# A change to a kernel

A Trainium2 kernel in raw Bass. Each change is traced through the code before it is run; then its result is given, and at the end why.

## The inputs

From the reference program:

~~~python
D_MODEL = 2048
BATCH = 1
SEQ = 256
DEPTH = 1
A_HEADS = 16
A_KV_HEADS = 4
A_HEAD_DIM = 64
A_GROUP = A_HEADS // A_KV_HEADS
WINDOW = 128
A_BLOCK = 128
A_Q_WIDTH = A_HEADS * A_HEAD_DIM
A_KV_WIDTH = A_KV_HEADS * A_HEAD_DIM
N_BUCKETS = 32
MAX_DISTANCE = 128
B_HEADS = 4
B_KEY_DIM = 128
B_VAL_DIM = 256
B_QK_WIDTH = B_HEADS * B_KEY_DIM
B_V_WIDTH = B_HEADS * B_VAL_DIM
B_GATE_RANK = 16
B_GATE_TAU = 16.0
B_CHUNK = 64
D_FF = -(-(8 * D_MODEL) // (3 * 256)) * 256
EPS = 1e-6
NEG_INF = -1e30
IN_SPLITS = (A_Q_WIDTH, A_KV_WIDTH, A_KV_WIDTH,
             B_QK_WIDTH, B_QK_WIDTH, B_V_WIDTH, B_GATE_RANK, B_V_WIDTH,
             D_MODEL, D_MODEL)
IN_WIDTH = sum(IN_SPLITS)
CHUNK = 64
Q_BLOCK = 128
ROPE_THETA = 500000.0
N_MEM = 256
MLA_HEADS = 8
MLA_NOPE = 128
MLA_ROPE = 64
MLA_V = 128
MLA_Q_LORA = 512
MLA_KV_LORA = 256
DSA_HEADS = 8
DSA_HEAD_DIM = 128
DSA_ROT = DSA_HEAD_DIM // 4
IDX_HEADS = 16
IDX_DIM = 64
IDX_ROT = IDX_DIM // 4
TOPK_MAX = 256
X_HEADS = 4
def setup_inputs(seed=0):
    out = dict(first_inputs(seed))
    for name, value in second_inputs(seed + 1).items():
        if name != "x":
            out[name + "_2"] = value
    return out
def setup_inputs(seed=0):
    import zlib
    import numpy as np
    out = dict(_drawn_inputs(seed))
    spreads = {}
    factors = {'sinks': 4.952,
     'gla_norm_g': 3.458,
     'g_cq_2': 8.0,
     'g_ckv_2': 8.0,
     'g_cross_2': 8.0,
     'g_mem_2': 8.0,
     'g_mlp_2': 9.563,
     'g_final_2': 7.934}
    for name, (base, spread) in spreads.items():
        noise = np.random.default_rng([zlib.crc32(name.encode()), seed]).standard_normal(out[name].shape)
        drawn = base * np.exp(spread * noise) if base else spread * noise
        out[name] = __import__('jax').numpy.asarray(drawn.astype(out[name].dtype))
    for name, factor in factors.items():
        out[name] = (out[name] * factor).astype(out[name].dtype)
    return out
~~~

## The kernel

This version passes the check below. Parts that the changes do not touch are left out, as marked.

~~~python
from contextlib import ExitStack
import numpy as np
import concourse.bass as bass
from concourse import mybir
F32 = mybir.dt.float32
F32R = mybir.dt.float32r
I32 = mybir.dt.int32
ALU = mybir.AluOpType
ACT = mybir.ActivationFunctionType
X = mybir.AxisListType.X
P = 128
SEQ, D = 256, 2048
# ... lines 13 to 20 left out
A_HEADS, A_KV, A_DIM = 16, 4, 64
G_HEADS, G_KEY, G_VAL, G_RANK, CHUNK = 4, 128, 256, 16, 64
M_HEADS, M_NOPE, M_ROPE, M_VAL = 8, 128, 64, 128
S_HEADS, S_DIM, S_ROT = 8, 128, 32
I_HEADS, I_DIM, I_ROT = 16, 64, 16
# ... lines 26 to 30 left out
C_HEADS, C_DIM = 4, 128
# ... lines 32 to 39 left out
C_IDENT, C_TRI, C_REST, C_CAUSAL, C_ZERO, C_CMASK, C_IND, C_FREQ, C_HOT = 0, 128, 256, 384, 512, 640, 768, 770, 802
C_BIASW = 384
BIAS_PIECES = 4
BIAS_HEADS = 16 // BIAS_PIECES
# ... lines 44 to 47 left out
    same = s // CHUNK == t // CHUNK
# ... lines 49 to 54 left out
    half = M_ROPE // 2
# ... lines 56 to 60 left out
    seen = (dist >= 0) & (dist < 128)
# ... lines 62 to 67 left out
TRANSPOSES = {
}
def xp(name, src, col, width, n, dst, idx, mode):
    TRANSPOSES[name] = (src, col, width, n, dst, idx, mode)
# ... lines 72 to 95 stand in the diff
    xp(f"sk{j}", "dsa", 1024 + 512 * j, 128, 4, "skT", 4 * j, "dve")
    xp(f"s{j}", "dsa", 512 * j, 128, 4, "xT", 8 + 4 * j, "split")
xp("ck", "ckv", 0, 128, 4, "ckT", 0, "act")
xp("cqq", "cqo", 0, 128, 4, "cqT", 0, "dve")
for name, src, i0 in (("hid0", "hb0", 0), ("glu6", "hb0", 20), ("glu5", "hb0", 16), ("relu6", "hb1", 20),
                      ("relu4", "hb1", 12)):
# ... lines 102 to 105 left out
    for kind, heads in (("A", A_HEADS), ("M", M_HEADS), ("S", S_HEADS), ("C", C_HEADS)):
# ... lines 107 to 110 left out
GROUPS = attention_groups()
GROUP0 = {k: [g[0] for g in GROUPS].index(k) for k in "AMSC"}
NGROUPS = {k: sum(g[0] == k for g in GROUPS) for k in "AMSC"}
def attention_slots(kind):
    a, n = GROUP0[kind], NGROUPS[kind]
    slots = []
    for j in range(n + 2):
        slot = [("scores", a + j)] if j < n else []
        if 0 <= j - 1 < n:
            slot.append(("probs_T", a + j - 1))
        if 0 <= j - 2 < n:
            slot.append(("output", a + j - 2))
        slots.append(slot)
    return slots
NORM_OF = {"w_k_cross_2": 0, "w_v_cross_2": 0, "w_in": 1, "w_ffn_gate": 2, "w_ffn_up": 2, "w_in_2": 4, "w_q_cross_2": 5,
           "w_up_2": 6}
def make_block(w, k0, kc, c0, n, lhs, l0, evac, arg=0, needs=()):
    return dict(w=w, k0=k0, kc=kc, c0=c0, n=n, lhs=lhs, l0=l0, evac=evac, arg=arg, needs=needs, norm=NORM_OF.get(w))
# ... lines 129 to 133 left out
def both(name):
    return [("T", name, t) for t in range(NT)]
def weave(dense, slots, every):
    out, slots, n = [], list(slots), 0
# ... lines 138 to 163 left out
def schedule():
    S = []
# ... lines 166 to 168 left out
        T = [("T", f"mem{j}", t) for j in range(4)]
# ... lines 170 to 188 left out
    for j in range(4):
# ... lines 190 to 196 stand in the diff
    slots += [[("gla_att", t)] for t in range(NT)]
    slots += [[("gla_out", t, h)] for t in range(NT) for h in (0, 2)]
# ... lines 199 to 230 left out
    for j in range(4):
        dense += block_steps("w_kvb_2", 0, 2, 512 * j, 512, "cT", 4, "mkv", 512 * j, () if j else ("ckv",))
    dense += [("rope", "mq")]
# ... lines 234 to 242 stand in the diff
    S += weave(w(IN2_QD + 2560, 512, "dsa", 2560), [[], [], [], [], both("a0"), both("a1")], 1)
# ... lines 244 to 246 left out
    slots = [both("sq0") + both("sk0")] + [both("sq1") + both("sk1")] + attention_slots("S") + [both("s0"), both("s1")]
# ... lines 248 to 267 left out
    S += [("gain", 7)] + block_steps(*relu(1)) + both("hid0")
# ... lines 269 to 286 left out
def number(steps):
    out, shapes, wrote, seen = [], {}, {}, {}
    c = dict(tile=0, lead=0, block=0, unit=0, split=0, hidden=0, squares=0, root=0, gained=0)
    ahead = 0
    for s in steps:
        kind = s[0]
        at = dict(c, nth=seen.get(kind, 0))
        seen[kind] = at["nth"] + 1
        if kind in ("tile", "part"):
# ... lines 296 to 326 left out
        elif kind in ("rstd", "c_norm", "gla_norm"):
# ... lines 328 to 332 left out
        elif kind in UNIT_STEPS:
            if kind == "probs_T":
                wrote["probs", s[1]] = c["unit"]
            if kind == "T":
                if TRANSPOSES[s[1]][0] == "u":
                    j = TRANSPOSES[s[1]][1] // 512
                    at["gained"] = wrote.get(("gained", j, s[2]))
                    at["norm"] = wrote["norm"]
# ... lines 341 to 347 stand in the diff
            assert c["unit"] % 2 == 0 and c["block"] % 2 == 0, s
# ... lines 349 to 365 left out
def build(nc, t_in, out):
    SCHEDULE, TILES, LAST_UNIT, SHAPES = schedule()
    ctx = ExitStack()
    with ctx:
        def sem(name):
            return ctx.enter_context(nc.semaphore(name))
        base = (nc.sbuf_base + 63) // 64 * 64
        top = [base]
        def put(name, shape, dt=F32, at=None):
# ... lines 375 to 383 left out
        xT = (put("xT_hi", [P, DC, SEQ], F32R), put("xT_lo", [P, DC, SEQ], F32R))
# ... lines 385 to 392 left out
        def arena(name, shape, at, dt=F32):
            return put(name, shape, dt, at=ARENA + int(at * K))
        sigB = put("sigB", [P, NT, D], at=X0)
        sigA = arena("sigA", [P, NT, D], 0)
# ... lines 397 to 400 left out
        qkva = arena("qkva", [P, NT, 1536], 24)
        gla = arena("gla", [P, NT, 2048], 36)
        SH = 52
        mem_sb = arena("mem_sb", [P, NT, D], 24)
        u_x = arena("u_x", [P, NT, D], 24)
# ... lines 406 to 413 stand in the diff
        la = arena("la", [P, NT, 512], SH)
        eb = arena("eb", [P, NT, 512], SH + 4)
        enb = arena("enb", [P, NT, 512], SH + 8)
        kst = arena("kst", [P, NT, 512], SH + 12)
        gqT = arena("gqT", [P, G_HEADS, SEQ], SH + 16)
        gkT = arena("gkT", [P, G_HEADS, SEQ], SH + 20)
        attT = arena("attT", [P, NT, G_HEADS, P], SH + 24)
        state = arena("state", [P, 3, G_HEADS, G_VAL], SH + 28)
        glowT = arena("glowT", [32, 1, SEQ], SH + 40)
        decay = arena("decay", [P, 16], SH + 41)
        yT = (arena("yT_hi", [P, DC, SEQ], SH, F32R), arena("yT_lo", [P, DC, SEQ], SH + 16, F32R))
# ... lines 425 to 428 left out
        sinks_b = arena("sinks_b", [P, A_HEADS], SH2 + 3.125)
        relb = arena("relb", [33, A_HEADS], SH2 + 3.1875)
        brow = arena("brow", [A_HEADS, C_BIASW], SH + 46)
        hT = (arena("hT_hi", [P, 24, SEQ], 0, F32R), arena("hT_lo", [P, 24, SEQ], 24, F32R))
        hb = arena("hb", [P, 2, NT, 512], 48)
        sil = arena("sil", [P, NT, 512], 56)
        u = arena("u", [P, NT, D], 64)
# ... lines 436 to 447 stand in the diff
        mout = arena("mout", [P, NT, 1024], 27)
        mkv = arena("mkv", [P, NT, 2048], 39)
        s2 = arena("s2", [P, 2, 2, 258], 55)
# ... lines 451 to 457 stand in the diff
        gcq = arena("gcq", [P, 768], 101)
# ... lines 459 to 466 left out
        ckT = arena("ckT", [P, C_HEADS, SEQ], 8)
        cqo = arena("cqo", [P, NT, 512], 12)
        cqT = arena("cqT", [P, C_HEADS, SEQ], 16)
        coT = (arena("coT_hi", [P, 4, SEQ], 20, F32R), arena("coT_lo", [P, 4, SEQ], 24, F32R))
        acc = [[ctx.enter_context(nc.psum_tensor(f"acc{p}{t}", [P, 512], F32)) for t in range(NT)] for p in range(2)]
        bank = [ctx.enter_context(nc.psum_tensor(f"unit{i}", [P, 512], F32)) for i in range(2)]
        psS = ctx.enter_context(nc.psum_tensor("psS", [P, 2, 256], F32))
        psO = ctx.enter_context(nc.psum_tensor("psO", [P, 2, 256], F32))
# ... lines 475 to 481 left out
        acc_free = [[sem(f"acc{p}{t}_free") for t in range(NT)] for p in range(2)]
        unit_done = sem("unit_done")
        unit_hi = sem("unit_hi")
        unit_free = [sem(f"unit{i}_free") for i in range(2)]
        sc_done = sem("scores_done")
# ... lines 487 to 498 left out
        ckv_kept, ckv_back = sem("ckv_kept"), sem("ckv_back")
        bias_kept, bias_in = sem("bias_kept"), [sem(f"bias_in{i}") for i in range(BIAS_PIECES)]
# ... lines 501 to 505 left out
        mean_ready, rstd_ready = sem("mean_ready"), sem("rstd_ready")
# ... lines 507 to 518 left out
        angles_ready, trig_ready = sem("angles_ready"), sem("trig_ready")
# ... lines 520 to 525 stand in the diff
                eng.wait_ge(acc0_done, b + 1)
            else:
                eng.wait_ge(tile_done, last_tile + 1)
        def block_read(eng, b, t):
            eng.wait_ge(acc_free[b % 2][t], b // 2 + 1)
# ... lines 531 to 534 left out
        def over_rms(norm, t):
            if norm is None:
                return 1.0
            c = 13 + 2 * t if norm == 4 else 4 * norm + t
            return stat[:, c:c + 1]
# ... lines 540 to 542 left out
        BLOCK = {}
        for s, at in SCHEDULE:
            if s[0] == "evac":
# ... lines 546 to 563 stand in the diff
                return ckv[:, 0, t, i * 128:(i + 1) * 128]
            return SRC[src][:, t, col + i * width:col + (i + 1) * width]
        def heads_view(which, t):
            if which == "idx":
                return idx[:, t, 0:1088].rearrange("p (h d) -> p h d", d=I_DIM), I_ROT // 2
# ... lines 569 to 576 stand in the diff
            scale = {"M": (M_NOPE + M_ROPE) ** -0.5, "S": S_DIM ** -0.5, "C": C_DIM ** -0.5}[kind]
            return s2, p2, pT2, scale, 128
        def values(kind, kt, h):
            if kind == "A":
                return qkva[:, kt, 1280 + (h // 4) * 64:1280 + (h // 4 + 1) * 64]
            if kind == "M":
                return mkv[:, kt, h * 256 + 128:(h + 1) * 256]
# ... lines 584 to 592 stand in the diff
        ident = cst[:, C_IDENT:C_IDENT + P]
# ... lines 594 to 648 left out
        def _(pool):
            steps = [0]
            def after(ins):
                steps[0] += 1
                ins.then_inc(pool_step, 1)
                pool.wait_ge(pool_step, steps[0])
# ... lines 655 to 662 left out
            for t in range(NT):
# ... lines 664 to 669 stand in the diff
                v = stat[:, c0:c0 + n]
# ... lines 671 to 680 stand in the diff
                pool.tensor_tensor(x1, tmp[0], tmp[1], ALU.subtract)
                last = pool.tensor_tensor(x2, tmp[2], tmp[3], ALU.add)
                last.then_inc(roped[which], 1)
                pool.wait_ge(roped[which], t + 1)
            for s, at in SCHEDULE:
# ... lines 686 to 779 left out
                elif s[0] == "c_squares":
# ... lines 781 to 788 stand in the diff
                              "mq": [("mq", 384 * j) for j in range(4)],
# ... lines 790 to 795 left out
        def _(act):
# ... lines 797 to 815 left out
            for s, at in SCHEDULE:
                U, B = at["unit"], at["block"]
# ... lines 818 to 847 left out
                elif s[0] == "T":
                    name, t = s[1], s[2]
                    _, _, w, n, dst, i0, mode = TRANSPOSES[name]
# ... lines 851 to 856 stand in the diff
                        for c in range(i0, i0 + n):
                            ins = act.activation(memT[0][:, c, t * P:(t + 1) * P], bank[U % 2][:, (c - i0) * P:(c - i0 + 1) * P],
# ... lines 859 to 866 stand in the diff
                                       ACT.Copy, scale=scale).then_inc(unit_free[U % 2], 1)
                elif s[0] == "evac":
                    b, what, arg, n = B, s[1]["evac"], s[1]["arg"], s[1]["n"]
                    last = at["tile"] - 1
                    ac = acc[b % 2]
                    if what == "ckv":
                        acc_ready(act, b, 0, last)
                        norm_known(act, 0, 1)
                        act.activation(ckv1[:, arg, 0, :], ac[0][:], ACT.Copy, scale=over_rms(0, 0)).then_inc(
                            acc_free[b % 2][0], 1)
                    elif what in BUF and 0 in s[2]:
                        if what == "gla" and arg == 0:
# ... lines 879 to 886 stand in the diff
                            acc_ready(act, b, t, last)
# ... lines 888 to 890 left out
                            act.activation(obg[:, t, arg:arg + n - skip], ac[t][:, skip:n], ACT.Tanh,
                                           scale=stat[:, 6 + t:7 + t]).then_inc(
                                obg_tanh, 1)
                    elif what in ("silu", "relu2"):
                        for t in range(NT):
                            acc_ready(act, b, t, last)
                            norm_known(act, s[1]["norm"], at["root"])
                            act.activation(sil[:, t, :] if what == "silu" else hb[:, arg, t, :], ac[t][:],
                                           ACT.Silu if what == "silu" else ACT.Relu,
# ... lines 900 to 905 stand in the diff
                                acc_free[b % 2][t], 1)
                elif s[0] == "scores":
                    g = s[1]
                    kind, t, h, nk = GROUPS[g]
                    _, pb, _, _, _ = attention(kind)
# ... lines 911 to 1014 left out
        def _(pe):
# ... lines 1016 to 1030 left out
                if 1 in ts:
                    ins.then_inc(tile_done, 1)
# ... lines 1033 to 1041 stand in the diff
                if src == "mem":
                    pe.wait_ge(mem1_in if t else mem0_in[col // 512], 16)
                elif src == "u":
                    pe.wait_ge(gained, at["gained"] + 1)
                elif name[:3] == "glu":
                    block_read(pe, at["block"] - 1, t)
# ... lines 1048 to 1054 stand in the diff
                    pe.wait_ge(gq_ready if name == "gq" else gk_ready, t + 1)
                elif name[:2] == "ya":
                    pe.wait_ge(out_done, GROUP0["A"] + NGROUPS["A"])
                elif name[:2] == "yb":
                    pe.wait_ge(ob_ready, t + 1)
                elif src == "merged":
                    pe.wait_ge(merged_ready, 2 * (col // 512) + t + 1)
                elif src == "idx":
                    pe.wait_ge(roped["idx"], t + 1)
                elif name in ("cq", "ckv"):
# ... lines 1065 to 1070 stand in the diff
                    pe.wait_ge(roped["mq"], t + 1)
                elif src == "mr":
                    pe.wait_ge(roped["mq"], t + 1)
# ... lines 1074 to 1080 left out
                elif name in ("s0", "s1"):
                    pe.wait_ge(out_done, GROUP0["S"] + NGROUPS["S"])
                elif name == "ck":
                    pe.wait_ge(ckv_back, 16)
                elif name == "cqq":
# ... lines 1086 to 1101 stand in the diff
                    bank_free(U)
                    ps = bank[U % 2]
# ... lines 1104 to 1109 left out
                elif s[0] == "gain_T":
                    pe.wait_ge(ident_in, 16)
                    pe.wait_ge(gain_mem_in, 16)
                    pe.transpose(psO[:, 0, 0:DC], gain_rows[:], ident[0:DC, 0:DC]).then_inc(gain_turned, 1)
                elif s[0] == "T":
# ... lines 1115 to 1121 stand in the diff
                    if g == GROUP0[kind] and kind != "C":
                        units_read(pe, LAST_UNIT[LAST_T[kind], 1])
                    if kind == "C" and (g - GROUP0["C"]) % (C_HEADS // 2) == 0:
# ... lines 1125 to 1141 stand in the diff
                    _, _, pT, _, dv = attention(kind)
                    units_read(pe, LAST_UNIT["probs", g])
# ... lines 1144 to 1149 left out
                    if kind == "S" and g == GROUP0["S"]:
                        for j in range(6):
                            for tt in range(NT):
# ... lines 1153 to 1159 stand in the diff
                    pe.wait_ge(small_in, 16 * 7)
                    pe.wait_ge(const_in, 16)
                    pe.matmul(ps[0:A_HEADS, 0:C_BIASW], relb[0:33, :], cst[0:33, C_HOT:C_HOT + C_BIASW],
                              start=True, stop=True).then_inc(unit_done, 1)
# ... lines 1164 to 1196 left out
                elif s[0] == "gla_out":
# ... lines 1198 to 1211 left out
                    ins.then_inc(unit_done, 1)
                elif s[0] == "idx":
                    t, h = s[1], s[2]
# ... lines 1215 to 1224 stand in the diff
                    U -= 0 if glu else 2
                    def pieces(j, t):
                        return [hb[:, j, t, c * P:(c + 1) * P] for c in range(4)]
                    with pe.Fori(1, n if glu else n // 2) as r:
                        for j in range(2):
                            for k in range(8):
                                dense_tile(T0 + 8 * j + k, j, B // 2 + r, xT, CK * k, CK, 512, k == 0, k == 7, r * 16)
                            for t in range(NT):
                                if j == 0:
                                    pe.wait_ge(unit_free[t], U // 2 + (r - 1 if glu else 2 * r - 1))
                                    if glu:
# ... lines 1236 to 1246 stand in the diff
                        for j in range(2):
                            for k in range(n):
                                if j == 0 and k in (0, n - 2):
                                    for t in range(NT):
                                        pe.wait_ge(unit_free[t], U // 2 - (k == 0))
# ... lines 1252 to 1254 left out
        def _(dve):
            steps = [0]
            def after(ins):
                steps[0] += 1
                ins.then_inc(dve_step, 1)
                dve.wait_ge(dve_step, steps[0])
# ... lines 1261 to 1286 left out
            for s, at in SCHEDULE:
# ... lines 1288 to 1300 left out
                elif s[0] == "rstd":
# ... lines 1302 to 1306 left out
                    if n == 3:
                        after(dve.tensor_tensor_reduce(sums[:, 8, t], sums[:, 8, t], ones, 1.0 / D, 0.0, ALU.mult, ALU.add,
                                                       stat[:, c + 1:c + 2]))
                        ins = dve.scalar_tensor_tensor(out=stat[:, c + 1:c + 2], in0=stat[:, c:c + 1], scalar=EPS,
# ... lines 1311 to 1322 left out
                elif s[0] == "scaled":
# ... lines 1324 to 1332 left out
                    else:
                        dve.wait_ge(gain_in[n], 16)
                        ins = dve.scalar_tensor_tensor(out=u[:, t, c], in0=x_sb[:, t, c], scalar=r, in1=gain[:, c],
                                                       op0=ALU.mult, op1=ALU.mult)
                    ins.then_inc(result_ready[1], 1)
                elif s[0] == "T":
                    name, t = s[1], s[2]
                    _, _, w, n, dst, i0, mode = TRANSPOSES[name]
# ... lines 1341 to 1346 stand in the diff
                            q = slice(t * P, (t + 1) * P)
                            ins = dve.scalar_tensor_tensor(out=memT[1][:, c, q], in0=bank[U % 2][:, (c - i0) * P:(c - i0 + 1) * P],
# ... lines 1349 to 1357 left out
                elif s[0] == "evac":
# ... lines 1359 to 1361 left out
                    if what == "ckv":
                        acc_ready(dve, b, 1, last)
                        norm_known(dve, 0, 1)
                        dve.tensor_scalar(ckv1[:, arg, 1, :], ac[1][:], over_rms(0, 1), None, ALU.mult).then_inc(
                            acc_free[b % 2][1], 1)
# ... lines 1367 to 1374 stand in the diff
                            dve.wait_ge(obg_tanh, 2 * (b - BLOCK["obg", 0]) + t + 1)
                            v = obg[:, t, arg:arg + n - skip]
                            dve.scalar_tensor_tensor(out=v, in0=v, scalar=1.0, in1=ac[t][:, skip:n], op0=ALU.add,
                                                     op1=ALU.mult).then_inc(acc_free[b % 2][t], 1)
# ... lines 1379 to 1398 left out
                    elif what == "add":
# ... lines 1400 to 1403 left out
                        for t in s[2]:
                            acc_ready(dve, b, t, last)
                            v = x_sb[:, t, arg:arg + 512]
                            dve.tensor_tensor(v, v, ac[t][:], ALU.add).then_inc(acc_free[b % 2][t], 1)
                elif s[0] == "scores":
# ... lines 1409 to 1416 stand in the diff
                        dve.wait_ge(exp_done, g - 1)
                    dve.wait_ge(sc_done, g + 1)
                    dst, src = sb_[:, g % 2, :, 0:nk], psS[:, :, 0:nk]
                    if kind == "C":
# ... lines 1421 to 1427 stand in the diff
                            mask = sel[:, t, 0:nk].unsqueeze(1).broadcast_to([P, 2, nk])
                        ins = dve.scalar_tensor_tensor(out=dst, in0=src, scalar=scale, in1=mask, op0=ALU.mult, op1=ALU.add)
# ... lines 1430 to 1436 stand in the diff
                                      negate=True).then_inc(max_done, 1)
                elif s[0] == "output":
                    g = s[1]
                    kind, t, h, nk = GROUPS[g]
                    dv = attention(kind)[4]
# ... lines 1442 to 1611 left out
~~~

## The check

Each version is built for the chip and then run in the instruction-level simulator with its race detector on. The run must end, and the outputs must be finite and agree with the reference within bounds. A version can fail by a data race, a semaphore race, a deadlock, NaN or inf, wrong values, a read of memory that it has not written, or a refusal by the build. The simulator fills memory that was never written with NaN and refuses most reads of bytes that still belong to an earlier tile.

## Change 1, to the kernel above

~~~diff
--- before.py
+++ after.py
@@ -72,24 +72,23 @@
 for j in range(4):
     xp(f"mem{j}", "mem", 512 * j, 128, 4, "memT", 4 * j, "gain")
     xp(f"u{j}", "u", 512 * j, 128, 4, "xT", 4 * j, "split")
-    xp(f"aq{j}", "qkva", 256 * j, 64, 4, "aqT", 4 * j, "act" if j % 2 else "dve")
     xp(f"merged{j}", "merged", 512 * j, 128, 4, "xT", 4 * j, "split")
-xp("ak", "qkva", 1024, 64, 4, "akT", 0, "act")
+xp("ak", "qkva", 1024, 128, 2, "akT", 0, "halves")
 for j in range(2):
+    xp(f"aq{j}", "qkva", 512 * j, 128, 4, "aqT", 4 * j, "split")
+    xp(f"iq{j}", "idx", 512 * j, 128, 4, "iqT", 4 * j, "split")
     xp(f"ya{j}", "qkva", 512 * j, 128, 4, "yT", 4 * j, "split")
     xp(f"yb{j}", "gla", 512 * j, 128, 4, "yT", 8 + 4 * j, "split")
 xp("glow", "glow", 0, 16, 1, "glowT", 0, "dve")
 xp("gq", "gla", 0, 128, 4, "gqT", 0, "act")
 xp("gk", "gla", 512, 128, 4, "gkT", 0, "act")
-for j in range(4):
-    xp(f"iq{j}", "idx", 256 * j, 64, 4, "iqT", 4 * j, "act" if j % 2 else "dve")
-xp("ik", "idx", 1024, 64, 1, "ikT", 0, "act")
+xp("ik", "idx", 960, 128, 2, "ikT", 0, "halves")
 xp("cq", "c", 0, 128, 4, "cT", 0, "split")
 xp("ckv", "c", 512, 128, 2, "cT", 4, "split")
-xp("kr", "c", 768, 64, 1, "krT", 0, "act")
+xp("kr", "c", 704, 128, 2, "krT", 0, "halves")
+xp("mr", "mr", 0, 128, 4, "mrT", 0, "split")
 for j in range(2):
     xp(f"mq{j}", "mq", j, 128, 4, "mqT", 4 * j, "act")
-    xp(f"mr{j}", "mr", j, 64, 4, "mrT", 4 * j, "dve")
     xp(f"mk{j}", "mkv", j, 128, 4, "mkT", 4 * j, "act")
     xp(f"a{j}", "mout", 512 * j, 128, 4, "xT", 4 * j, "split")
     xp(f"sq{j}", "dsa", 512 * j, 128, 4, "sqT", 4 * j, "act")
@@ -190,7 +189,7 @@
         dense += w(IN1_GA + 512 * j, 512, "sigA", 512 * j)
     for j in range(4):
         dense += w(IN1_GB + 512 * j, 512, "sigB", 512 * j)
-    slots = [both(f"aq{j}") for j in range(4)] + [both("ak")] + attention_slots("A")
+    slots = [both(f"aq{j}") for j in range(2)] + [both("ak")] + attention_slots("A")
     slots += [both("glow"), [("gate_z", 0), ("gate_z", 1)], [], [("gate_log",)], [], [("gate_sum", 0)], [("gate_sum", 1)],
               [("gate_rest", 0)], [("gate_rest", 1)], [], [("gate_decay",)], both("gq"), both("gk")]
     slots += [[("state", n, h)] for n in range(3) for h in (0, 2)]
@@ -234,9 +233,9 @@
     for j in range(5):
         dense += w(IN2_QD + 512 * j, 512, "dsa", 512 * j)
         dense += [("rope", "dsa")] * (j == 3)
-    slots = [[], [], []] + [both(f"iq{j}") for j in range(4)] + [both("ik")]
+    slots = [[], [], []] + [both(f"iq{j}") for j in range(2)] + [both("ik")]
     slots += [[("idx", t, h)] for t in range(NT) for h in range(0, I_HEADS, 2)]
-    slots += [both(f"mk{j}") for j in range(2)] + [both(f"mq{j}") for j in range(2)] + [both(f"mr{j}") for j in range(2)]
+    slots += [both(f"mk{j}") for j in range(2)] + [both(f"mq{j}") for j in range(2)] + [both("mr")]
     rounds = [("topk", t, r) for t in range(NT) for r in range(TOPK // 8)]
     slots += [m + rounds[2 * i:2 * i + 2] for i, m in enumerate(attention_slots("M"))]
     S += weave(dense, slots, 1)
@@ -341,7 +340,7 @@
                 wrote[s[1], s[2]] = c["unit"]
                 if s[1] == "u3":
                     wrote[f"u3 of {wrote['norm']}"] = c["unit"]
-                c["split"] += TRANSPOSES[s[1]][6] in ("split", "gain")
+                c["split"] += TRANSPOSES[s[1]][6] in ("split", "gain", "halves")
             c["unit"] += 1
         elif kind in ("swiglu_up", "relu2_up"):
             n = s[2] - 1 if kind == "swiglu_up" else s[2] // 2 - 1
@@ -406,8 +405,8 @@
         ckv1 = arena("ckv1", [P, 2, NT, 512], SH + 32)
         memT = (arena("memT_hi", [P, DC, SEQ], SH, F32R), arena("memT_lo", [P, DC, SEQ], SH + 16, F32R))
         bias = arena("bias", [P, A_HEADS, SEQ], SH)
-        aqT = arena("aqT", [64, A_HEADS, SEQ], SH + 16)
-        akT = arena("akT", [64, A_KV, SEQ], SH + 32)
+        aqT = (arena("aqT_hi", [P, A_HEADS // 2, SEQ], SH + 16, F32R), arena("aqT_lo", [P, A_HEADS // 2, SEQ], SH + 24, F32R))
+        akT = (arena("akT_hi", [P, A_KV // 2, 2, SEQ], 0, F32R), arena("akT_lo", [P, A_KV // 2, 2, SEQ], 4, F32R))
         s1 = arena("s1", [P, 2, 2, 258], SH + 36)
         p1 = arena("p1", [P, 2, 2, 258], SH + 40.25)
         pT1 = arena("pT1", [P, 2, 4, P], SH + 44.5)
@@ -436,12 +435,12 @@
         gain = arena("gain", [P, D], 96)
         gain4 = arena("gain4", [P, D], 80)
         idx = arena("idx", [P, NT, 1104], 0)
-        iqT = arena("iqT", [64, I_HEADS, SEQ], 9)
-        ikT = arena("ikT", [64, 1, SEQ], 25)
+        iqT = (arena("iqT_hi", [P, I_HEADS // 2, SEQ], 9, F32R), arena("iqT_lo", [P, I_HEADS // 2, SEQ], 17, F32R))
+        ikT = (arena("ikT_hi", [P, 1, 2, SEQ], 59.25, F32R), arena("ikT_lo", [P, 1, 2, SEQ], 61.25, F32R))
         mqT = arena("mqT", [P, M_HEADS, SEQ], 0)
-        mrT = arena("mrT", [64, M_HEADS, SEQ], 8)
+        mrT = (arena("mrT_hi", [P, M_HEADS // 2, SEQ], 8, F32R), arena("mrT_lo", [P, M_HEADS // 2, SEQ], 12, F32R))
         mkT = arena("mkT", [P, M_HEADS, SEQ], 16)
-        krT = arena("krT", [64, 1, SEQ], 26)
+        krT = (arena("krT_hi", [P, 1, 2, SEQ], 25, F32R), arena("krT_lo", [P, 1, 2, SEQ], 102.25, F32R))
         sqT = arena("sqT", [P, S_HEADS, SEQ], 0)
         skT = arena("skT", [P, S_HEADS, SEQ], 8)
         mq = arena("mq", [P, NT, 1536], 27)
@@ -451,7 +450,7 @@
         p2 = arena("p2", [P, 2, 2, 258], 59.25)
         pT2 = arena("pT2", [P, 2, 4, P], 63.5)
         rel = arena("rel", [P, 2, 2, SEQ], 55)
-        work = arena("work", [P, 2, SEQ], 101)
+        work = arena("work", [P, 2, SEQ], 100)
         dsa = arena("dsa", [P, NT, 3072], 68)
         c_sb = arena("c_sb", [P, NT, 832], 68)
         cT = (arena("cT_hi", [P, 6, SEQ], 75, F32R), arena("cT_lo", [P, 6, SEQ], 81, F32R))
@@ -520,6 +519,7 @@
         roped = {k: sem(f"roped_{k}") for k in ("idx", "kr", "mq", "dsa")}
         c_squares, c_normed = sem("c_squares"), sem("c_normed")
         rel_used = sem("rel_used")
+        key_zeros = {k: sem(f"key_zeros_{k}") for k in ("ak", "ik", "kr")}
         dve_step, pool_step = sem("dve_step"), sem("pool_step")
         def acc_ready(eng, b, t, last_tile):
             if t == 0:
@@ -546,18 +546,19 @@
                 BLOCK[s[1]["evac"], s[1]["arg"]] = at["block"]
         BUF = dict(qkva=qkva, gla=gla, glow=glow, idx=idx, c=c_sb, mq=mq, mkv=mkv, dsa=dsa, cqo=cqo)
         SRC = dict(mem=mem_sb, qkva=qkva, gla=gla, glow=glow, merged=sigA, idx=idx, c=c_sb, mout=mout, dsa=dsa, cqo=cqo)
-        LHS = dict(memT=memT, xT=xT, yT=yT, cT=cT, coT=coT, hT=hT)
-        DST = dict(aqT=aqT, akT=akT, glowT=glowT, gqT=gqT, gkT=gkT, iqT=iqT, ikT=ikT, krT=krT, mqT=mqT, mrT=mrT,
-                   mkT=mkT, sqT=sqT, skT=skT, ckT=ckT, cqT=cqT)
+        LHS = dict(memT=memT, xT=xT, yT=yT, cT=cT, coT=coT, hT=hT, aqT=aqT, iqT=iqT, mrT=mrT, akT=akT, ikT=ikT, krT=krT)
+        DST = dict(glowT=glowT, gqT=gqT, gkT=gkT, mqT=mqT, mkT=mkT, sqT=sqT, skT=skT, ckT=ckT, cqT=cqT)
         SRC.update(hb0=hb[:, 0], hb1=hb[:, 1])
         def piece(name, i, t, norm):
             src, col, width, _, _, _, _ = TRANSPOSES[name]
             if src == "u":
                 return (u_x if norm == 1 else u)[:, t, col + i * width:col + (i + 1) * width]
             if src == "mq":
-                return mq[:, t, (4 * col + i) * 192:(4 * col + i) * 192 + 128]
+                return mq[:, t, 384 * (2 * col + i // 2) + 128 * (i % 2):384 * (2 * col + i // 2) + 128 * (i % 2 + 1)]
             if src == "mr":
-                return mq[:, t, (4 * col + i) * 192 + 128:(4 * col + i + 1) * 192]
+                return mq[:, t, 384 * i + 256:384 * i + 384]
+            if name in ("ik", "kr") and i:
+                return SRC[src][:, t, col + 64:col + 128]
             if src == "mkv":
                 return mkv[:, t, (4 * col + i) * 256:(4 * col + i) * 256 + 128]
             if src == "ckv":
@@ -569,8 +570,15 @@
             if which == "kr":
                 return c_sb[:, t, 768:832].rearrange("p (h d) -> p h d", d=M_ROPE), M_ROPE // 2
             if which == "mq":
-                return mq[:, t, :].rearrange("p (h d) -> p h d", d=M_NOPE + M_ROPE)[:, :, M_NOPE:], M_ROPE // 2
+                return mq[:, t, :].rearrange("p (j c) -> p j c", c=384)[:, :, 256:].rearrange(
+                    "p j (i d) -> p j i d", d=M_ROPE), M_ROPE // 2
             return dsa[:, t, 0:2048].rearrange("p (h d) -> p h d", d=S_DIM), S_ROT // 2
+        HALVES = ((slice(0, 64), 0), (slice(64, P), 1))
+        def half_pieces(name, bk, r, j):
+            v = bank[bk][r, 0:2 * P].rearrange("p (c q) -> p c q", q=P)
+            return v if name == "ak" else v[:, 1 - j:2 - j]
+        def two_heads(kind, h):
+            return slice(8 * (h // 8) + h // 2 % 4, 8 * (h // 8) + h // 2 % 4 + 5, 4) if kind == "A" else slice(h, h + 2)
         def attention(kind):
             if kind == "A":
                 return s1, p1, pT1, A_DIM ** -0.5, A_DIM
@@ -584,9 +592,20 @@
             if kind == "S":
                 return dsa[:, kt, 2048 + h * 128:2048 + (h + 1) * 128]
             return ckv[:, 1, kt, h * 128:(h + 1) * 128]
+        NHEADS = {"A": A_HEADS, "M": M_HEADS, "S": S_HEADS, "C": C_HEADS}
+        def left(b, nth, t):
+            what, arg, n, ac = b["evac"], b["arg"], b["n"], acc[nth % 2][t]
+            to = BUF[what][:, t, arg:arg + n]
+            if what == "qkva" and arg < A_HEADS * A_DIM:
+                return [(to.rearrange("p (r g d) -> p g r d", r=4, g=2), ac[:].rearrange("p (g r d) -> p g r d", r=4, g=2))]
+            if what == "mq":
+                heads = ac[:, 0:n].rearrange("p (i d) -> p i d", i=2)
+                return [(to[:, 0:256].rearrange("p (i d) -> p i d", i=2), heads[:, :, 0:M_NOPE]),
+                        (to[:, 256:384].rearrange("p (i d) -> p i d", i=2), heads[:, :, M_NOPE:])]
+            return [(to, ac[:, 0:n])]
         def outputs(kind, t, h, dv):
             to = {"A": qkva, "M": mout, "S": dsa, "C": cqo}[kind]
-            return to[:, t, h * dv:(h + 2) * dv].rearrange("p (i v) -> p i v", i=2)
+            return to[:, t, 0:NHEADS[kind] * dv].rearrange("p (i v) -> p i v", v=dv)[:, two_heads(kind, h), :]
         def turned(name, bk, w, n):
             v = bank[bk][0:w, 0:n * P].rearrange("p (c q) -> p c q", q=P)
             return v[:, :, ::-1] if name[:2] in ("aq", "ya") else v
@@ -664,6 +683,12 @@
                 pool.dma_start(pos_i[:, t:t + 1], t_in["positions_2"][0, t * P:(t + 1) * P].unsqueeze(1)).then_inc(small_in, 16)
             roots = [0]
             after(pool.memset(stat[:, 100:108], -0.5))
+            def zeros(name):
+                for i, v in enumerate(LHS[name + "T"]):
+                    for r, j in HALVES:
+                        pool.memset(v[r, :, 1 - j, :].bitcast(F32), 0.0).then_inc(key_zeros[name], 1)
+                        pool.wait_ge(key_zeros[name], 2 * i + j + 1)
+            zeros("ak")
             def rstd(c0, n):
                 roots[0] += 1
                 pool.wait_ge(mean_ready, roots[0])
@@ -671,10 +696,13 @@
                 pool.tensor_tensor(v, v, stat[:, 100:100 + n], ALU.pow).then_inc(rstd_ready, 1)
             def rotate(which, t):
                 v, half = heads_view(which, t)
-                n = v.shape[1]
-                x1, x2 = v[:, :, 0:half], v[:, :, half:2 * half]
+                n = int(np.prod(v.shape[1:-1]))
+                x1, x2 = v[..., 0:half], v[..., half:2 * half]
                 cos, sin = (trig[:, i, t, 0:32:32 // half].unsqueeze(1).broadcast_to([P, n, half]) for i in range(2))
                 tmp = [rtmp[:, i, 0:n * half].rearrange("p (h f) -> p h f", f=half) for i in range(4)]
+                if which == "mq":
+                    cos, sin = (c.unsqueeze(1).broadcast_to([P, 4, 2, half]) for c in (cos[:, 0:2], sin[:, 0:2]))
+                    tmp = [x.rearrange("p (j i) f -> p j i f", i=2) for x in tmp]
                 for dst, a, b in zip(tmp, (x1, x2, x2, x1), (cos, sin, cos, sin)):
                     last = pool.tensor_tensor(dst, a, b, ALU.mult)
                 after(last)
@@ -781,8 +809,11 @@
                     pool.wait_ge(x_normed, 8)
                     rows(gcq[:, 0:512], t_in["g_cq_2"][0], gcq_in)
                     rows(gcq[:, 512:768], t_in["g_ckv_2"][0], gcq_in)
+                    zeros("ik")
                 elif s[0] == "angles":
                     pool.wait_ge(trig_ready, 2)
+                    pool.wait_ge(c_normed, 4)
+                    zeros("kr")
                 elif s[0] == "rope":
                     which = s[1]
                     blocks = {"idx": [("idx", 368 * j) for j in range(3)], "kr": [("c", 416)],
@@ -851,6 +882,11 @@
                     if mode == "split":
                         act.wait_ge(unit_done, U + 1)
                         hi(name, U % 2, w, n, LHS[dst], i0, t)
+                    elif mode == "halves":
+                        act.wait_ge(unit_done, U + 1)
+                        for r, j in HALVES:
+                            ins = act.activation(LHS[dst][0][r, :, j, t * P:(t + 1) * P], half_pieces(name, U % 2, r, j), ACT.Copy)
+                        ins.then_inc(unit_hi, 1)
                     elif mode == "gain":
                         act.wait_ge(gain_T_ready, 1)
                         act.wait_ge(unit_done, U + 1)
@@ -859,8 +895,6 @@
                                                  ACT.Copy, scale=gain_T[:, c:c + 1])
                         ins.then_inc(unit_hi, 1)
                     elif mode == "act":
-                        if name == "ak" and t == 0:
-                            act.wait_ge(ckv_kept, 16)
                         act.wait_ge(unit_done, U + 1)
                         scale = G_KEY ** -0.5 if name == "gq" else 1.0
                         act.activation(DST[dst][0:w, i0:i0 + n, t * P:(t + 1) * P], turned(name, U % 2, w, n),
@@ -879,8 +913,9 @@
                             act.wait_ge(gained, 8)
                         acc_ready(act, b, 0, last)
                         norm_known(act, s[1]["norm"], at["root"])
-                        act.activation(BUF[what][:, 0, arg:arg + n], ac[0][:, 0:n], ACT.Copy,
-                                       scale=over_rms(s[1]["norm"], 0)).then_inc(acc_free[b % 2][0], 1)
+                        for to, src in left(s[1], b, 0):
+                            ins = act.activation(to, src, ACT.Copy, scale=over_rms(s[1]["norm"], 0))
+                        ins.then_inc(acc_free[b % 2][0], 1)
                     elif what == "obg":
                         skip = G_RANK if arg == 0 else 0
                         for t in range(NT):
@@ -900,6 +935,8 @@
                                            scale=over_rms(s[1]["norm"], t)).then_inc(acc_free[b % 2][t], 1)
                     elif what in ("sigA", "sigB"):
                         buf = sigA if what == "sigA" else sigB
+                        if what == "sigA" and arg == 0:
+                            act.wait_ge(sc_done, GROUP0["A"] + NGROUPS["A"])
                         for t in range(NT):
                             acc_ready(act, b, t, last)
                             act.activation(buf[:, t, arg:arg + 512], ac[t][:], ACT.Tanh, scale=stat[:, 6 + t:7 + t]).then_inc(
@@ -1033,9 +1070,9 @@
             def bank_free(n):
                 if n >= 2:
                     pe.wait_ge(unit_free[n % 2], n // 2)
-            def transpose_pieces(bk, pieces, w):
+            def transpose_pieces(bk, pieces):
                 for i, a in enumerate(pieces):
-                    ins = pe.transpose(bank[bk][0:w, i * P:(i + 1) * P], a, ident)
+                    ins = pe.transpose(bank[bk][0:a.shape[1], i * P:(i + 1) * P], a, ident)
                 ins.then_inc(unit_done, 1)
             def source_ready(name, t, at):
                 src, col, w, _, _, _, _ = TRANSPOSES[name]
@@ -1048,7 +1085,7 @@
                 elif name == "hid0" or name[:4] == "relu":
                     pe.wait_ge(h2_ready, at["hidden"] - (4 if name == "hid0" else 2) + t + 1)
                 elif name[:2] in ("aq", "ak"):
-                    block_read(pe, BLOCK["qkva", col // 512 * 512], t)
+                    block_read(pe, BLOCK["qkva", col], t)
                 elif name == "glow":
                     block_read(pe, BLOCK["obg", 0], t)
                 elif name in ("gq", "gk"):
@@ -1065,6 +1102,7 @@
                     pe.wait_ge(c_normed, t + 1 if name == "cq" else t + 3)
                 elif name == "kr":
                     pe.wait_ge(roped["kr"], t + 1)
+                    pe.wait_ge(c_normed, t + 3)
                 elif src == "mq":
                     for j in range(4):
                         block_read(pe, BLOCK["mq", 384 * j], t)
@@ -1086,16 +1124,13 @@
                     block_read(pe, BLOCK["cqo", 0], t)
                 elif name == "co":
                     pe.wait_ge(out_done, GROUP0["C"] + C_HEADS // 2 * (t + 1))
-            def score_terms(kind, h, t):
+            def pair_products(out, lhs, pair, t, keys, g, nk, terms=(0, 1, 2)):
                 q = slice(t * P, (t + 1) * P)
-                if kind == "A":
-                    return [(aqT[:, h, q], akT[:, h // 4])]
-                if kind == "M":
-                    return [(mqT[:, h, q], mkT[:, h]), (mrT[:, h, q], krT[:, 0])]
-                if kind == "S":
-                    return [(sqT[:, h, q], skT[:, h])]
-                return [(cqT[:, h, q], ckT[:, h])]
-            LAST_T = {"A": "ak", "M": "mr1", "S": "sk1", "C": "cqq"}
+                for m in terms:
+                    a, k = ((0, 0), (1, 0), (0, 1))[m]
+                    ins = pe.matmul(out[:, :, 0:nk], lhs[a][:, pair, q], keys[k][:, g, :, 0:nk], start=m == 0, stop=m == 2)
+                return ins
+            LAST_T = {"A": "ak", "M": "mr", "S": "sk1", "C": "cqq"}
             for s, at in SCHEDULE:
                 U, B = at["unit"], at["block"]
                 if s[0] in UNIT_STEPS:
@@ -1115,7 +1150,7 @@
                     name, t = s[1], s[2]
                     _, _, w, n, _, _, _ = TRANSPOSES[name]
                     source_ready(name, t, at)
-                    transpose_pieces(U % 2, [piece(name, i, t, at.get("norm")) for i in range(n)], w)
+                    transpose_pieces(U % 2, [piece(name, i, t, at.get("norm")) for i in range(n)])
                 elif s[0] == "scores":
                     g = s[1]
                     kind, t, h, nk = GROUPS[g]
@@ -1125,17 +1160,28 @@
                         units_read(pe, LAST_UNIT["cqq", t])
                     if g:
                         pe.wait_ge(sc_read, g)
-                    for i in range(2):
-                        terms = score_terms(kind, h + i, t)
-                        for m, (q, k) in enumerate(terms):
-                            ins = pe.matmul(psS[:, i, 0:nk], q, k[:, 0:nk], start=m == 0, stop=m == len(terms) - 1)
+                    if kind == "A":
+                        if g == GROUP0["A"]:
+                            pe.wait_ge(key_zeros["ak"], 4)
+                        ins = pair_products(psS, aqT, h // 2, t, akT, h // 8, nk)
+                    if kind == "M":
+                        if g == GROUP0["M"]:
+                            pe.wait_ge(key_zeros["kr"], 4)
+                        pair_products(psS, mrT, h // 2, t, krT, 0, nk, (0, 1))
+                    if kind != "A":
+                        lhs, keys = {"M": (mqT, mkT), "S": (sqT, skT), "C": (cqT, ckT)}[kind]
+                        for i in range(2):
+                            ins = pe.matmul(psS[:, i, 0:nk], lhs[:, h + i, t * P:(t + 1) * P], keys[:, h + i, 0:nk],
+                                            start=kind != "M", stop=kind != "M")
+                    if kind == "M":
+                        ins = pair_products(psS, mrT, h // 2, t, krT, 0, nk, (2,))
                     ins.then_inc(sc_done, 1)
                 elif s[0] == "probs_T":
                     g = s[1]
                     kind, t, h, nk = GROUPS[g]
                     pb = attention(kind)[1]
                     pe.wait_ge(exp_done, g + 1)
-                    transpose_pieces(U % 2, [pb[:, g % 2, i, c * P:(c + 1) * P] for i in range(2) for c in range(nk // P)], P)
+                    transpose_pieces(U % 2, [pb[:, g % 2, i, c * P:(c + 1) * P] for i in range(2) for c in range(nk // P)])
                 elif s[0] == "output":
                     g = s[1]
                     kind, t, h, nk = GROUPS[g]
@@ -1153,7 +1199,7 @@
                                 block_read(pe, BLOCK["dsa", 512 * j], tt)
                     for i in range(2):
                         for kt in range(nk // P):
-                            ins = pe.matmul(psO[:, i, 0:dv], pT[:, g % 2, i * (nk // P) + kt, :], values(kind, kt, h + i),
+                            ins = pe.matmul(psO[:, i, 0:dv], pT[:, g % 2, i * (nk // P) + kt, :], values(kind, kt, range(NHEADS[kind])[two_heads(kind, h)][i]),
                                             start=kt == 0, stop=kt == nk // P - 1)
                     ins.then_inc(out_acc, 1)
                 elif s[0] == "bias_row":
@@ -1215,10 +1261,9 @@
                     nk = SEQ if t else P
                     if at["nth"] == 0:
                         units_read(pe, LAST_UNIT["ik", 1])
-                    for i in range(2):
-                        ins = pe.matmul(ps[:, i * SEQ:i * SEQ + nk], iqT[:, h + i, t * P:(t + 1) * P], ikT[:, 0, 0:nk],
-                                        start=True, stop=True)
-                    ins.then_inc(unit_done, 1)
+                        pe.wait_ge(key_zeros["ik"], 4)
+                    pair_products(ps[:].rearrange("p (i k) -> p i k", i=2), iqT, h // 2, t, ikT, 0, nk).then_inc(
+                        unit_done, 1)
                 elif s[0] in ("swiglu_up", "relu2_up"):
                     glu, n = s[0] == "swiglu_up", s[2]
                     T0, B, h = at["tile"] - 16, B - 2, at["hidden"] - 4
@@ -1236,11 +1281,11 @@
                                         pe.wait_ge(acc_free[1][t], B // 2 + r)
                                     else:
                                         pe.wait_ge(h2_ready, h - 2 + t + 1 + r * 4)
-                                    transpose_pieces(t, pieces(0 if glu else 1, t), P)
+                                    transpose_pieces(t, pieces(0 if glu else 1, t))
                                 elif not glu:
                                     pe.wait_ge(unit_free[t], U // 2 + 2 * r)
                                     pe.wait_ge(h2_ready, h + t + 1 + r * 4)
-                                    transpose_pieces(t, pieces(0, t), P)
+                                    transpose_pieces(t, pieces(0, t))
                 elif s[0] == "down":
                     n, T0 = s[3] // CK, at["tile"]
                     with pe.Fori(0, 2) as r:
@@ -1341,6 +1386,13 @@
                     if mode == "split":
                         dve.wait_ge(unit_hi, at["split"] + 1)
                         lo(name, U % 2, w, n, LHS[dst], i0, t)
+                    elif mode == "halves":
+                        dve.wait_ge(unit_hi, at["split"] + 1)
+                        for r, j in HALVES:
+                            q = slice(t * P, (t + 1) * P)
+                            ins = dve.tensor_tensor(LHS[dst][1][r, :, j, q], half_pieces(name, U % 2, r, j),
+                                                    LHS[dst][0][r, :, j, q].bitcast(F32), ALU.subtract)
+                        ins.then_inc(unit_free[U % 2], 1)
                     elif mode == "gain":
                         dve.wait_ge(unit_hi, at["split"] + 1)
                         for c in range(i0, i0 + n):
@@ -1367,8 +1419,9 @@
                     elif what in BUF and 1 in s[2]:
                         acc_ready(dve, b, 1, last)
                         norm_known(dve, s[1]["norm"], at["root"])
-                        dve.tensor_scalar(BUF[what][:, 1, arg:arg + n], ac[1][:, 0:n], over_rms(s[1]["norm"], 1), None,
-                                          ALU.mult).then_inc(acc_free[b % 2][1], 1)
+                        for to, src in left(s[1], b, 1):
+                            ins = dve.tensor_scalar(to, src, over_rms(s[1]["norm"], 1), None, ALU.mult)
+                        ins.then_inc(acc_free[b % 2][1], 1)
                     elif what == "obg":
                         skip = G_RANK if arg == 0 else 0
                         for t in range(NT):
@@ -1409,8 +1462,9 @@
                     g = s[1]
                     kind, t, h, nk = GROUPS[g]
                     sb_, _, _, scale, _ = attention(kind)
-                    if kind == "A" and t == 0 and h % BIAS_HEADS == 0:
-                        dve.wait_ge(bias_in[h // BIAS_HEADS], 16)
+                    if kind == "A" and t == 0 and h % 8 == 0:
+                        dve.wait_ge(bias_in[h // 4], 16)
+                        dve.wait_ge(bias_in[h // 4 + 1], 16)
                     if g == GROUP0["A"]:
                         dve.wait_ge(ckv_kept, 16)
                     if g >= 2:
@@ -1421,7 +1475,7 @@
                         ins = dve.tensor_scalar(dst, src, scale, None, ALU.mult)
                     else:
                         if kind == "A":
-                            mask = bias[:, h:h + 2, SEQ - nk:SEQ]
+                            mask = bias[:, two_heads(kind, h), SEQ - nk:SEQ]
                         elif kind == "M":
                             mask = cst[:, C_CMASK + P - nk:C_CMASK + P].unsqueeze(1).broadcast_to([P, 2, nk])
                         else:
@@ -1430,7 +1484,7 @@
                     ins.then_inc(sc_read, 1)
                     w = nk
                     if kind == "A":
-                        after(dve.tensor_copy(sb_[:, g % 2, :, nk:nk + 1], sinks_b[:, h:h + 2].unsqueeze(2)))
+                        after(dve.tensor_copy(sb_[:, g % 2, :, nk:nk + 1], sinks_b[:, two_heads(kind, h)].unsqueeze(2)))
                         w = nk + 1
                     dve.wait_ge(sc_read, g + 1)
                     dve.tensor_reduce(stat[:, 40 + 2 * (g % 2):42 + 2 * (g % 2)], sb_[:, g % 2, :, 0:w], X, ALU.max,
~~~

### Trace

1. Hunks in order.
- Transpose table: `aq`, `iq` become two 128-wide "split" entries, `mr` one; `ak`, `ik`, `kr` become "halves".
- Schedule slots shrink to match; `number` counts "halves" in `split`.
- Arena: `aqT`, `akT`, `iqT`, `ikT`, `mrT`, `krT` become F32R hi/lo pairs; `akT` goes to 0, `ikT` to 59.25, `krT` to 25 and 102.25; `work` moves to 100.
- New semaphores `key_zeros`; `LHS`/`DST` move names.
- `piece`, `heads_view`, `half_pieces`, `two_heads`, `left`, `outputs` change layout.
- Pool: `zeros` at start, at `c_squares` and at `angles`; `rotate` takes 4-D views.
- Act: a halves branch, the `ckv_kept` wait removed, `left`, and a `sc_done` wait before `sigA`.
- PE: transposes sized by `a.shape[1]`, a `kr` wait, `pair_products`, new score and idx matmuls.
- DVE: halves branch, `left`, two bias waits, strided mask and sinks.

2. Query order for A. `left` sends source head 4g+r of a 512 block to position 2r+g. Pair r of block 0 is heads r and r+4, so pair 0 is (0,4) and pair 3 is (3,7). `two_heads("A", 0)` is slice(0,5,4), heads 0,4; h=6 gives 3,7; h=14 gives slice(11,16,4), heads 11,15. The query pair index `h // 2` for h=14 is 7, written by `aq1` piece 3. These agree, and sinks, bias, `values` and `outputs` use the same slice.

3. Keys for A. `ak` reads columns 1024..1151 and 1152..1279. Rows 0..63 of the two pieces are key heads 0 and 2, rows 64..127 heads 1 and 3. The halves branch writes rows 0..63 into slot 0 and rows 64..127 into slot 1, for both groups. Heads r and r+4 use key heads 0 and 1, which are `akT[:, 0, 0]` and `akT[:, 0, 1]`; `h // 8` picks the group. With the other half zero, column block i of the product contains only head i's dot product. The arithmetic holds.

4. Are the zero halves written? `v[r, :, 1 - j, :]` zeroes slot 1 on rows 0..63 and slot 0 on rows 64..127, for hi and lo. That is four increments, with waits 1, 2, 3, 4. PE waits for 4 before the first A score, first idx and first M score. The memsets touch SBUF only, which Pool may write. The data writers touch the complementary cells, so no order between them is needed.

5. `ik` and `kr` pieces. For `ik`, piece 0 is 960..1087 and piece 1 is 1024..1087, 64 wide, so `bank[0:64, 128:256]` is written. `half_pieces` takes `v[:, 1:2]` for rows 0..63 and `v[:, 0:1]` for rows 64..127. Both name columns 1024..1087 and read only written PSUM. For `kr`, 704..831 includes part of the normalised c columns; could that read race? The added `c_normed, t + 3` wait orders it.

6. MLA. A 384 block becomes nope0, nope1, rope0, rope1. `mq1` piece 3 reads 384*3+128..384*3+256, head 7's nope. `mr` piece i reads 384*i+256..+384. `rotate` sees [P,4,2,64], half 32, n = 8; `cos[:, 0:2]` broadcasts to [P,4,2,32], matching `tmp`. Pair h//2 matches `krT` slot i.

7. PSUM. `psS` is 2 KiB in a partition, one bank, and the product has at most 512 columns. In M, term 0 starts over both halves, then term 1, then the per-head matmuls with start False, then term 2 with stop. A second start inside the group would clear the first head's bits, since the Trainium skill (PSUM page) says `first_mm` clears the whole bank on the touched quadrants. There is only one start. The idx product also starts once per bank. Transposed outputs are read with no further accumulation.

8. Arena in KiB. `idx` ends at 8.625; `iqT` 9..17..25; `krT_hi` 25..27; `mq` from 27. `mqT` 0..8, `mrT` 8..16, `mkT` 16..24 lie over `iqT`, but their writers follow transposes queued on PE after the idx matmuls, and the skill's TensorE page has matmuls completing in program order. `ikT` 59.25..63.25 clears `rel`, which ends at 59, and lies under `p2`, written only after M scores that PE issues after idx. `work` 100..102 and `krT_lo` 102.25..104.25 are disjoint. `krT_lo` overlaps `gcq`, hence Pool's `c_normed` 4 wait. The arena limit and lines 459 to 466 are left out, so 104.25 and the move of `work` cannot be checked against them.

9. `akT` 0..8 lies under `sigA` 0..16. Act waits for `sc_done` of all A groups before the first `sigA` write. Could that hang Act before its own A exponentials? It could if the `sigA` evac preceded the last A score step in the schedule. The slots place that step at index 3+15 = 18; `sigA` blocks are appended after earlier dense blocks, and a full-depth block has eight tiles. The weave rate and order are left out, so no cycle is shown. Tenants of 0..8 at the start of the run are also unlisted.

10. Could Pool hang at `angles` on `c_normed` 4? Only if the c norm work that Pool serves comes later; lines 199 to 230 are left out. It remains a possibility, not a finding.

11. Removed `ckv_kept` on Act: old `akT` stood at 84..88 inside `ckv1` 84..92. New `aqT` ends at 84, and `s1` at 88 keeps its DVE wait. The removal follows the move.

12. Counts. Halves raise `unit_hi` once on Act and `unit_free` once on DVE. `number` adds one to `split`, so `at["split"] + 1` stays in step. In `left` the increment sits on the last of up to two reads; the skill gives ScalarE and VectorE as strict FIFO. Bias pieces hold four heads; pair (0,4) needs pieces 0 and 1, and both are awaited.

13. The riskiest new access is `akT` under `sigA`, closed by Act's `sc_done` wait, with the hidden schedule positions at `sigA` and `angles` as the remaining doubt. Nothing printed fails, so the forecast is a pass, with deadlock the likeliest way to be wrong.

Verdict before the run: it passes the check (chance of passing: 75 in 100).

### Result

The version passed the check. It also gave the right result on a Trainium2 chip.

## Why change 1 passed

A near version failed with a data race:

~~~text
RaceCondition: Serialization hazard (Pool instruction with Q7 core 0 writing SBUF partitions 64-79 then Pool instruction with Q7 core 4 writing SBUF partitions 64-79): the earlier instruction is Pool instruction #17 and engine Pool is only synchronized with Pool instructions through #13 when the current instruction issues; two Q7 cores both reading, or both writing, the same 16 SBUF partitions at the same time can corrupt data and hang the Pool engine (seen on trn2 hardware). Make the Pool engine wait for the earlier instruction's completion before it issues the current one.
Earlier instruction:
[cut]
~~~

From that version to this one (the hunks that bear on the fault; 3 others are left out):

~~~diff
--- before.py
+++ after.py
@@ -685,7 +685,8 @@
             after(pool.memset(stat[:, 100:108], -0.5))
             def zeros(name):
-                for v in LHS[name + "T"]:
+                for i, v in enumerate(LHS[name + "T"]):
                     for r, j in HALVES:
                         pool.memset(v[r, :, 1 - j, :].bitcast(F32), 0.0).then_inc(key_zeros[name], 1)
+                        pool.wait_ge(key_zeros[name], 2 * i + j + 1)
             zeros("ak")
             def rstd(c0, n):
~~~

The place most easily broken is `zeros`, which issues four Pool memsets per key buffer, alternating `slice(0, 64)` and `slice(64, P)`. In a Pool compute instruction the Q7 cores are counted from the operand's start partition. A memset starting at 0 therefore has cores 0 to 3 on partitions 0-63, and one starting at 64 has core 0 on partitions 64-79. The near version issued the memsets with no Pool wait between them or after the last. Its message names Q7 core 0 writing partitions 64-79, then core 4 writing the same partitions, with Pool synchronized only through #13 when #17 was still unconfirmed. Core 0 on 64-79 fits a memset of the upper half; core 4 there fits a Pool instruction starting at partition 0 and wider than 64 partitions, likely a full-width one after `zeros("ak")`; the cut message does not name it.

The passing version adds `pool.wait_ge(key_zeros[name], 2 * i + j + 1)`, giving waits 1, 2, 3, 4, so each memset has completed before Pool issues anything more. The rule comes from the message; the GPSIMD page supports it in that consecutive Pool instructions are no barrier between cores.

Three other hunks of the near diff are not printed; the message names only Pool instructions.

The trace in hindsight. The forecast was right, but no step weighed the Pool core hazard. Step 4 recounts waits 1, 2, 3, 4 correctly, yet uses them only for PE; its "no order between them is needed" is about the data writers, and the memsets' order against following Pool work goes unexamined. Step 13 names `akT` under `sigA` as riskiest, where the near run failed between a `zeros` memset and a later Pool instruction. False: step 8 puts `mqT` 0..8 over `iqT`, which starts at 9; `mqT` lies over `idx`, whose transposes also come earlier on PE. Unproved, though not shown false: step 9's "a full-depth block has eight tiles"; the printed `for k in range(8)` shows eight only for the up loops. Steps 8, 9 and 10 rest on left-out lines. The pass settles their doubts in the simulator and the chip result agrees: no hang at `sigA` or at `angles`, and the arena fits. Steps 2, 3, 5, 6, 7, 11 and 12 recount correctly.

To carry over. When a change adds Pool compute instructions whose operands start at different partitions, count the Q7 cores from each start and check that a wait or an explicit drain on Pool covers the earlier one before Pool issues the next in which a different core also reads, or also writes, the same 16 partitions.
